# A change to a kernel

A Trainium2 kernel in Tile. Each change is traced through the code before it is run; then its result is given, and at the end why.

## The inputs

From the reference program:

~~~python
D_MODEL = 1024
BATCH = 1
SEQ = 256
DEPTH = 1
CHUNK = 64
MEM_LEN = 256
CONV_DIM = D_MODEL
CONV_WIDTH = 3
SB_HEADS = 16
SB_HEAD_DIM = 64
SB_DIM = SB_HEADS * SB_HEAD_DIM
SB_BLOCK = 128
X_HEADS = 4
X_HEAD_DIM = 256
X_DIM = X_HEADS * X_HEAD_DIM
N_BRANCH = 3
D_FF = 4 * D_MODEL
EPS = 1e-6
IN_SPLITS = [CONV_DIM, CONV_DIM, CONV_DIM, SB_DIM, SB_DIM, SB_DIM, X_DIM, N_BRANCH * D_MODEL]
IN_COLS = int(sum(IN_SPLITS))
DEPTH_2 = 2
FOX_HEADS = 8
FOX_HEAD_DIM = 64
FOX_WIDTH = FOX_HEADS * FOX_HEAD_DIM
RET_HEADS = 4
RET_HEAD_DIM = 128
RET_WIDTH = RET_HEADS * RET_HEAD_DIM
MIX_WIDTH = FOX_WIDTH + RET_WIDTH
IN_COLS_2 = 3 * FOX_WIDTH + FOX_HEADS + 4 * RET_WIDTH
D_FF_2 = 4 * D_MODEL
Q_BLOCK = 128
RET_CHUNK = 128
ROPE_BASE = 10000.0
LN_EPS = 1e-5
GN_EPS = 1e-5
DEEPNORM_ALPHA = (2 * DEPTH_2) ** 0.25
DEEPNORM_BETA = (8 * DEPTH_2) ** -0.25
_drawn_inputs = setup_inputs
def setup_inputs(seed=0):
    out = dict(first_inputs(seed))
    for name, value in second_inputs(seed + 1).items():
        if name != "x":
            out[name + "_2"] = value
    return out
def setup_inputs(seed=0):
    import zlib
    import numpy as np
    out = dict(_drawn_inputs(seed))
    spreads = {}
    factors = {'g_mix': 2.689,
     'g_mem': 8.0,
     'q_norm_g': 8.0,
     'k_norm_g': 8.0,
     'g_mlp': 3.034,
     'ret_gn_g_2': 8.0}
    for name, (base, spread) in spreads.items():
        noise = np.random.default_rng([zlib.crc32(name.encode()), seed]).standard_normal(out[name].shape)
        drawn = base * np.exp(spread * noise) if base else spread * noise
        out[name] = __import__('jax').numpy.asarray(drawn.astype(out[name].dtype))
    for name, factor in factors.items():
        out[name] = (out[name] * factor).astype(out[name].dtype)
    return out
~~~

## The kernel

This version passes the check below. Parts that the changes do not touch are left out, as marked.

~~~python
from contextlib import ExitStack
import numpy as np
import concourse.bass as bass
import concourse.tile as tile
from concourse import mybir
from concourse._compat import with_exitstack
F32 = mybir.dt.float32
F32R = mybir.dt.float32r
BF16 = mybir.dt.bfloat16
AF = mybir.ActivationFunctionType
ALU = mybir.AluOpType
AX = mybir.AxisListType
D = 1024
S = 256
DFF = 4096
NB = 5
RB = 5
WMAX = 2112
EPS = 1e-6
LN_EPS = 1e-5
ALPHA = 4.0 ** 0.25
EXPLN = "natural_log_exp_and_others"
SIGM = "sigmoid_and_others"
SILU = "silu_and_others"
SQ0, SK0, SV0, XQ0, GT0 = 3072, 4096, 5120, 6144, 7168
FQ0, FK0, FV0, FL0, RQ0, RK0, RV0, RG0 = 0, 512, 1024, 1536, 1544, 2056, 2568, 3080
def make_consts():
# ... lines 28 to 57 left out
    c2 = np.concatenate([np.ascontiguousarray(p, dtype=f).reshape(128, -1) for p in parts], 1)
    return c1, np.ascontiguousarray(c2), sel
C2 = {}
_o = 0
for _n, _w in (("neg", 128), ("tri", 256), ("cos", 128), ("sin", 256), ("dec", 512), ("xi", 512), ("zeta", 4)):
    C2[_n] = (_o, _o + _w)
    _o += _w
C2W = _o
def build_plan():
    plan = []
    def wa(key, w, l, c0, n=256):
        plan.append((key, w, l, 0, 8, c0, n))
    def wb(key, w, l, c0, k0):
        plan.append((key, w, l, 128 * k0, 4, c0, 512))
    def mlp(tag, wu, wd, l):
        for n in range(2):
            for j in range(2):
                wb((tag, "up", n, j), wu, l, 512 * n, 4 * j)
        for g in range(2, 8):
            for c in (2 * g, 2 * g + 1):
                wa((tag, "up", c), wu, l, 256 * c)
            for n in range(2):
                wb((tag, "dn", g - 2, n), wd, l, 512 * n, 4 * (g - 2))
        for n in range(2):
            for g in (6, 7):
                wb((tag, "dn", g, n), wd, l, 512 * n, 4 * g)
    for n in range(2):
        for j in range(2):
            wb(("sv", n, j), "w_in", 0, SV0 + 512 * n, 4 * j)
    for i in range(4):
        wa(("sq", i), "w_in", 0, SQ0 + 256 * i)
        wa(("sk", i), "w_in", 0, SK0 + 256 * i)
        wa(("ch", i), "w_in", 0, 256 * i)
        wa(("cc", i), "w_in", 0, 2048 + 256 * i)
        wa(("cb", i), "w_in", 0, 1024 + 256 * i)
    def wbb(key, w, c0):
        for j in range(2):
            wb((*key, j), w, 0, c0, 4 * j)
    for b, wn in ((0, "w_conv_out"), (1, "w_sb_out")):
        for n in range(2):
# ... lines 98 to 107 left out
    for n in range(2):
        for j in range(2):
            wb(("wo", n, j), "w_out", 0, 512 * n, 4 * j)
    mlp("m0", "w_up", "w_down", 0)
    for l in range(2):
        for i in range(2):
            wa((l, "frq", i), "w_in_2", l, FL0 + 264 * i, 264 - 8 * i)
        for j in range(2):
            wb((l, "rk", j), "w_in_2", l, RK0, 4 * j)
        for i in range(2):
            wa((l, "fq", i), "w_in_2", l, FQ0 + 256 * i)
            wa((l, "fk", i), "w_in_2", l, FK0 + 256 * i)
        for j in range(2):
            wb((l, "fv", j), "w_in_2", l, FV0, 4 * j)
        for j in range(2):
            wb((l, "rv", j), "w_in_2", l, RV0, 4 * j)
        for i in range(2):
            wa((l, "rg", i), "w_in_2", l, RG0 + 256 * i)
        for j in range(2):
            for n in range(2):
                wb((l, "wo", n, j), "w_out_2", l, 512 * n, 4 * j)
        mlp(("ml", l), "w_ff1_2", "w_ff2_2", l)
    return plan
def pack_weights(inputs):
    plan = build_plan()
    flat = np.empty(sum(128 * k * n for _, _, _, _, k, _, n in plan), np.float32)
    o = 0
    for _, w, l, r0, k, c0, n in plan:
        for h in range(2):
            r = r0 + 64 * k * h
            m = 64 * k * n
            flat[o:o + m].reshape(128, k // 2, n)[:] = (
                inputs[w][l, r:r + 64 * k, c0:c0 + n].reshape(k // 2, 128, n).transpose(1, 0, 2))
            o += m
    return flat
class Stream:
    def __init__(self, nc, raw_pool, w_pool, flat):
        self.nc, self.raw_pool, self.w_pool, self.flat = nc, raw_pool, w_pool, flat
        self.plan = [(p[0], p[4], p[6]) for p in build_plan()]
        self.dma_i = self.split_i = self.used = self.freed = self.off = 0
        self.raws, self.tiles = {}, {}
        self.main = []
        self.extra = None
        self.extra_used = -1
    def lend(self, pool, last):
        self.extra = (pool, [p[0] for p in self.plan].index(last))
        self.extra_used = -1
    def slot(self, c):
        if self.extra is not None and c <= self.extra[1] and self.extra_used < self.freed:
            return 2
        return 1 if len(self.main) < NB or self.main[-NB] < self.freed else 0
    def room(self):
        c, h = divmod(self.split_i, 2)
        return c < len(self.plan) and (h == 1 or self.slot(c) > 0)
    def load(self, upto=RB):
        while self.dma_i < min(2 * len(self.plan), self.split_i + upto):
            _, k, n = self.plan[self.dma_i // 2]
            m = k * n // 2
            r = self.raw_pool.tile([128, WMAX // 2], F32, tag="raw", name="raw")[:, :m]
            self.nc.sync.dma_start(r, self.flat[self.off:self.off + 128 * m].rearrange("(p m) -> p m", p=128))
            self.off += 128 * m
            self.raws[self.dma_i] = r
            self.dma_i += 1
    def piece(self):
# ... lines 172 to 174 left out
        if h == 0:
# ... lines 176 to 180 left out
            self.tiles[c] = tuple(p.tile([128, WMAX], F32R, tag=t, name=t) for t in ("whi", "wlo"))
# ... lines 182 to 187 left out
    def pump(self, n):
        if self.split_i // 2 - self.used < 3:
            n += 1
        for _ in range(n):
            if self.room():
                self.piece()
    def get(self, key):
        c = self.used
        assert self.plan[c][0] == key, (self.plan[c][0], key)
        while self.split_i < 2 * (c + 1):
            assert self.room()
            self.piece()
        self.used += 1
        _, k, n = self.plan[c]
        return tuple(t[:, :k * n].rearrange("p (k n) -> p k n", n=n) for t in self.tiles.pop(c))
    def free(self, n=1):
        self.freed += n
@with_exitstack
def block_kernel(ctx: ExitStack, tc: tile.TileContext, a: dict, out: bass.AP, upto=None, dbg=None):
    nc = tc.nc
    ctx.enter_context(tc.manual_schedule())
    def pool(stack, name, bufs=1, side="left", space=None):
        kw = {} if space is None else {"space": space}
        return stack.enter_context(tc.tile_pool(name=name, bufs=bufs, side=side, reuse_waits="tile", **kw))
    kp = pool(ctx, "const")
    mh = kp.tile([128, 4], F32, name="mh")
    kp.tile([128, 88], F32, name="pad0")
    ident = kp.tile([128, 128], F32, name="ident")
# ... lines 216 to 218 left out
    rp.tile([128, 96], F32, name="pad1", bufs=1)
    accp = pool(ctx, "acc", 4, space=bass.MemoryType.PSUM)
    psum = ExitStack()
    ctx.push(psum)
    cur_ps = [None]
    sm = pool(ctx, "small", 4, side="right")
    def acc():
        return accp.tile([128, 512], F32, tag="acc", name="acc")
    def psum_mode(banks):
        psum.close()
        cur_ps[0] = (pool(psum, "aux", 4 // banks, space=bass.MemoryType.PSUM), banks)
    def aux():
        assert cur_ps[0][1] == 2
        return cur_ps[0][0].tile([128, 1024], F32, tag="aux", name="aux")
    def bank():
        assert cur_ps[0][1] == 1
        return cur_ps[0][0].tile([128, 512], F32, tag="bank", name="bank")
    psum_mode(2)
    W = Stream(nc, rp, wp, a["wpack"])
    sides = []
    def tick(n=1):
        for g in list(sides):
            if next(g, "end") == "end":
                sides.remove(g)
        W.pump(n)
    def start_side(g, now=True):
        if now:
            if next(g, "end") == "end":
                return
        sides.append(g)
    def finish(gens):
        while any(g in sides for g in gens):
            tick(0)
    def drain_sides():
        while sides:
            tick(0)
    cur_set = [None]
    def act_set(name):
        if cur_set[0] != name:
            nc.scalar.preload_act_table_set(name)
            cur_set[0] = name
    def tt(o, x, y, op):
        nc.vector.tensor_tensor(o, x, y, op=op)
    def stt(o, x, s, y, op0, op1):
        nc.vector.scalar_tensor_tensor(out=o, in0=x, scalar=s, in1=y, op0=op0, op1=op1)
    def split(hi, lo, src):
        nc.scalar.copy(hi, src)
        tt(lo, src, hi.bitcast(F32), ALU.subtract)
    def split_scaled(hi, lo, src, s):
        nc.scalar.mul(hi, src, s)
        stt(lo, src, s, hi.bitcast(F32), ALU.mult, ALU.subtract)
    def mm3(o, lh, ll, rh, rl, first, last):
        nc.tensor.matmul(o, lhsT=lh, rhs=rh, start=first, stop=False, skip_group_check=True)
        nc.tensor.matmul(o, lhsT=lh, rhs=rl, start=False, stop=False, skip_group_check=True)
        nc.tensor.matmul(o, lhsT=ll, rhs=rh, start=False, stop=last, skip_group_check=True)
    def heads(o, q, k):
        hs = [slice(64 * h, 64 * h + 64) for h in range(2)]
        for i, (a, b) in enumerate(((0, 0), (0, 1), (1, 0))):
            for h in range(2):
                nc.tensor.matmul(o[:, h, :], lhsT=q[a][hs[h]], rhs=k[b][hs[h]], start=i == 0, stop=i == 2,
                                 skip_group_check=True)
    def mm(o, l, r, first=True, last=True):
        nc.tensor.matmul(o, lhsT=l, rhs=r, start=first, stop=last, skip_group_check=True)
    def unit_a(o, w, nt, x):
        for k in range(8):
            ns = slice(nt * 128, nt * 128 + 128)
            mm3(o, w[0][:, k, ns], w[1][:, k, ns], x[0][:, k, :], x[1][:, k, :], k == 0, k == 7)
    def unit_b(o, w, t, x, k0=0, first=True, last=True):
        nk = w[0].shape[1]
        ts = slice(t * 128, t * 128 + 128)
        for k in range(nk):
            mm3(o, x[0][:, k0 + k, ts], x[1][:, k0 + k, ts], w[0][:, k, :], w[1][:, k, :],
                first and k == 0, last and k == nk - 1)
    def stream_w(key, x, evict):
        w = W.get(key)
        for nt in range(2):
            p = acc()
            ns = slice(nt * 128, nt * 128 + 128)
            for k in range(8):
                wide = lambda: mm(p.rearrange("p (s t) -> p s t", s=2), w[0][:, k, ns], x[2][:, k], k == 0, k == 7)
                if k < 7:
                    wide()
                mm(p[:, 0:S], w[1][:, k, ns], x[0][:, k, :], False, False)
                if k == 7:
                    wide()
            if nt:
                W.free()
            evict(nt, p.rearrange("p (s t) -> p t s", s=2))
            if not nt:
                tick()
    def stream_a(key, x):
        w = W.get(key)
        p = acc()
        pv = p.rearrange("p (n t) -> p n t", n=2)
        unit_a(pv[:, 0, :], w, 0, x)
        tick()
        unit_a(pv[:, 1, :], w, 1, x)
        W.free()
        return pv
    def stream_b(key, x, evict=None):
        p = [acc(), acc()]
        for j in range(2):
            w = W.get((*key, j))
            for t in range(2):
                unit_b(p[t], w, t, x, 4 * j, j == 0, j == 1)
                if t:
                    W.free()
                if j and evict is not None:
                    evict(t, p[t])
                if not (j and t):
                    tick()
        return p
    xt = ap.tile([128, 2, D], F32, tag="tok8", name="x")
    act_set(EXPLN)
# ... lines 333 to 337 left out
    gmix = ph0.tile([128, D], F32, name="gmix")
# ... lines 339 to 341 left out
    nc.sync.dma_start(xt[:, 1, :], xsrc[:, 1, :])
    W.load()
    nc.gpsimd.memset(mh, -0.5)
    wz = ph0.tile([128, 512], BF16, name="wz")
    nc.vector.memset(wz, 0.0)
    warm = acc()
    for _ in range(13):
        nc.tensor.matmul(warm, lhsT=wz[:, 0:128], rhs=wz, start=True, stop=True)
    def rstd_of(o, ss, n, scale, eps):
        v = sm.tile([128, 4], F32, tag="v", name="v")
        nc.vector.tensor_scalar(v[:, :n], ss, scale, eps, op0=ALU.mult, op1=ALU.add)
        nc.gpsimd.tensor_tensor(o, v[:, :n], mh[:, :n], op=ALU.pow)
    def transposes(o, src, n):
        for k in range(n):
            nc.tensor.transpose(o[:, k * 128:(k + 1) * 128], src[:, k * 128:(k + 1) * 128], ident)
    def to_T(src, xT, t):
        ts = slice(t * 128, t * 128 + 128)
        for h in range(2):
            p = acc()
            transposes(p, src[:, 512 * h:512 * h + 512], 4)
            ks = slice(4 * h, 4 * h + 4)
            split(xT[0][:, ks, ts], xT[1][:, ks, ts], p.rearrange("p (k t) -> p k t", k=4))
    def rms_tok(src, gb, dst):
        ss = sm.tile([128, 1], F32, tag="ss", name="ss")
        rs = sm.tile([128, 1], F32, tag="rs", name="rs")
        nc.scalar.activation(dst, src, AF.Square, accum_out=ss)
        rstd_of(rs, ss, 1, 1.0 / D, EPS)
        stt(dst, src, rs, gb, ALU.mult, ALU.mult)
    def new_xT():
        xT = ap.tile([128, 8, 2, S], F32R, tag="xT", name="xT")
        return xT[:, :, 0, :], xT[:, :, 1, :], xT
    hT = new_xT()
    ht = [ph0.tile([128, D], F32, name=f"ht{t}") for t in range(2)]
    ss = sm.tile([128, 2], F32, tag="ss2", name="ss2", bufs=3)
    rs = sm.tile([128, 1], F32, tag="rs", name="rs")
# ... lines 377 to 384 left out
    W.pump(0)
    to_T(ht[0], hT, 0)
    W.pump(0)
    def h_side():
        rms_tok(xt[:, 1, :], gmix, ht[1])
        yield
        yield
        to_T(ht[1], hT, 1)
        st0.close()
    start_side(h_side())
# ... lines 395 to 397 left out
    def ycur(name):
        return (yp.tile([128, 8, S], F32R, tag="yh", name=name + "h", bufs=2),
                yp.tile([128, 8, S], F32R, tag="yl", name=name + "l", bufs=2))
    v = None
    for n in range(2):
        ws = [W.get(("sv", n, j)) for j in range(2)]
        pp = [acc(), acc()]
        for t, j in ((0, 0), (0, 1), (1, 0), (1, 1)) if n == 0 else ((0, 0), (1, 0), (0, 1), (1, 1)):
            unit_b(pp[t], ws[j], t, hT, 4 * j, j == 0, j == 1)
            if t == 1:
                W.free()
            tick()
            if j == 1:
                if v is None:
                    finish(sides)
                    v = ap.tile([128, 2, D], F32, tag="tok8", name="v")
                nc.scalar.copy(v[:, t, 512 * n:512 * n + 512], pp[t])
    st1 = ExitStack()
    sp = pool(st1, "sb", side="right")
    smask = sp.tile([128, 768], F32, name="smask")
    dmask = sp.tile([128, 128], F32, name="dmask")
    nc.gpsimd.dma_start(smask, a["c1"][:, 128:896])
    nc.gpsimd.dma_start(dmask, a["c1"][:, 896:1024])
    qs = tuple(sp.tile([128, 2, S], F32R, name=f"q{i}") for i in range(2))
    kb = tuple(sp.tile([128, 2, S], F32R, name=f"kb{i}") for i in range(2))
    u = sp.tile([128, 2 * (S + 2)], F32, name="u").rearrange("p (n s) -> p n s", n=2)
    cw = sp.tile([128, 8, 3], F32, name="cw")
    sp.tile([128, 96], F32, name="pad2")
# ... lines 426 to 429 left out
    def sb_pair(g, nt, delay, gap):
        for _ in range(delay):
# ... lines 432 to 435 left out
        e = sp.tile([128, 768], F32, tag="e", name="e")
        r = sp.tile([128, 768], F32, tag="r", name="r", bufs=2)
# ... lines 438 to 450 left out
        for _ in range(gap):
# ... lines 452 to 457 left out
        pt = sp.tile([128, 2, 384], F32, tag="pt", name="pt")
        nc.scalar.copy(pt, p[:, 0:768].rearrange("p (h c) -> p h c", h=2))
        for _ in range(3):
# ... lines 461 to 469 left out
    for i in range(4):
# ... lines 471 to 479 left out
        chs = sp.tile([128, 2, S], F32, tag="chs", name="chs")
# ... lines 481 to 484 left out
        cv = sp.tile([128, 2, S], F32, tag="cv", name="cv")
# ... lines 486 to 495 left out
    merged = mp.tile([128, 2, D], F32, name="merged")
    def gate(b, n, dst):
        def evict(t, p):
            act_set(SIGM)
            nc.scalar.activation(dst[:, t, :], p, AF.Sigmoid)
        stream_b(("gate", b, n), hT, evict)
        tick()
    gst = ExitStack()
    gp = pool(gst, "gate")
    for n in range(2):
        sg = gp.tile([128, 2, 512], F32, tag="sg", name="sg")
# ... lines 507 to 515 left out
    def mem_side():
        gm = mtp.tile([128, D], F32, name="gmem")
        nc.sync.dma_start(gm, a["g_mem"][0].partition_broadcast(128))
        mt = [mtp.tile([128, D], F32, name=f"mem{t}") for t in range(2)]
        for t in range(2):
            nc.sync.dma_start(mt[t], a["mem"][0, t * 128:(t + 1) * 128, :])
        for _ in range(4):
            yield
        mn = [mtp.tile([128, D], F32, name=f"mn{t}") for t in range(2)]
# ... lines 525 to 532 left out
    for n in range(2):
        ns = slice(512 * n, 512 * n + 512)
        sg = gp.tile([128, 2, 512], F32, tag="sg", name="sg")
        gate(1, n, sg)
        def evict(t, p):
            tt(sg[:, t, :], p, sg[:, t, :], ALU.mult)
            tt(merged[:, t, ns], merged[:, t, ns], sg[:, t, :], ALU.add)
# ... lines 540 to 545 left out
    gq = xp.tile([128, S], F32, name="gq")
    gk = xp.tile([128, S], F32, name="gk")
# ... lines 548 to 550 left out
    def qk_prep(p, g, tag):
        n = [xp.tile([128, 2, S], F32, tag="n" + tag, name="n" + tag, bufs=2) for _ in range(2)]
        ss = sm.tile([128, 4], F32, tag="xss", name="xss")
        rs = sm.tile([128, 4], F32, tag="xrs", name="xrs")
        at = [(t, c, slice(S * c, S * c + S)) for t in range(2) for c in range(2)]
        for i, (t, c, cs) in enumerate(at):
            nc.scalar.activation(n[c][:, t, :], p[t][:, cs], AF.Square, accum_out=ss[:, i:i + 1])
        rstd_of(rs, ss, 4, 1.0 / S, EPS)
        for i, (t, c, cs) in enumerate(at):
            stt(n[c][:, t, :], p[t][:, cs], rs[:, i:i + 1], g, ALU.mult, ALU.mult)
        return n
    def qk_T(n, tag):
        pT = aux()
        for d in range(2):
            for t in range(2):
                nc.tensor.transpose(pT[:, 256 * d + 128 * t:256 * d + 128 * t + 128], n[:, t, 128 * d:128 * d + 128], ident)
        r = tuple(xp.tile([128, 2, S], F32R, tag=f"T{tag}{i}", name=f"T{tag}{i}") for i in range(2))
        split(r[0], r[1], pT[:, 0:512].rearrange("p (d t) -> p d t", d=2))
        return r
    def x_head(h, box):
# ... lines 571 to 585 left out
        for q in range(2):
            qsl = slice(128 * q, 128 * q + 128)
            for d in range(2):
                mm3(s[:, q, :], qT[0][:, d, qsl], qT[1][:, d, qsl], kT[0][:, d, :], kT[1][:, d, :], d == 0, d == 1)
        box[f"s{c}"] = True
        mx = sm.tile([128, 2], F32, tag="mx", name="mx")
        nc.vector.tensor_reduce(mx, s, AX.X, ALU.max)
        nc.vector.tensor_scalar(mx, mx, -0.0625, None, op0=ALU.mult)
        yield
        e = xp.tile([128, 2, S], F32, tag="nk", name="e", bufs=2)
        su = sm.tile([128, 2], F32, tag="su", name="su")
# ... lines 597 to 609 left out
        P = tuple(xp.tile([128, 2, S], F32R, tag=f"P{i}", name=f"P{i}") for i in range(2))
        split(P[0], P[1], pT[:, 0:512].rearrange("p (d t) -> p d t", d=2))
        yield
        while "v" not in box:
            yield
        yield
        vv = [x[:, :, S * c:S * c + S] for x in box["v"]]
        o = aux()[:, 0:512].rearrange("p (d q) -> p d q", d=2)
        for d in range(2):
            ds = slice(128 * d, 128 * d + 128)
            for m in range(2):
                mm3(o[:, d, :], vv[0][:, m, ds], vv[1][:, m, ds], P[0][:, m, :], P[1][:, m, :], m == 0, m == 1)
        split(ox[0][:, 2 * h:2 * h + 2, :], ox[1][:, 2 * h:2 * h + 2, :], o)
    for h in range(2):
        box = {}
        p = stream_b(("xk", h), memT)
        box["kn"] = qk_prep(p, gk, "k")
        sides.extend(x_head(2 * h + c, box) for c in range(2))
        tick()
        p = stream_b(("xq", h), hT)
        box["qn"] = qk_prep(p, gq, "q")
        tick()
        p = stream_b(("xv", h), memT)
        vv = tuple(xp.tile([128, 2, 512], F32R, tag=f"v{i}", name=f"v{i}") for i in range(2))
        for t in range(2):
            split(vv[0][:, t, :], vv[1][:, t, :], p[t])
        box["v"] = vv
        tick()
    gst.close()
    g2 = pool(yst, "g2").tile([128, 2, D], F32, name="g2")
# ... lines 640 to 645 left out
    x1 = ap.tile([128, 2, D], F32, tag="tok8", name="x1")
    for t in range(2):
        nc.sync.dma_start(x1[:, t, :], xsrc[:, t, :])
    gmlp = np1.tile([128, D], F32, name="gmlp")
    nc.sync.dma_start(gmlp, a["g_mlp"][0].partition_broadcast(128))
    mT = ycur("mT")
    def proj_quad(chunks, x, half, before=None, orders=((0, 1, 2, 3), (0, 1, 2, 3))):
        ws = [(W.get(key), n, j) for key, n, j in chunks]
        for t in range(2):
            pp = [bank(), bank()]
            seen = set()
            for i, c in enumerate(orders[t]):
                w, n, j = ws[c]
                if before is not None and i == 2 and t == 0:
                    before()
                unit_b(pp[n], w, t, x, 4 * j, n not in seen, n in seen)
                if t == 1:
                    W.free()
                if n in seen:
                    half(t, n, pp[n])
                seen.add(n)
                tick(1)
    def rms_half(t, n, bank, xtok, gb, dst, xT, cell):
        ns = slice(512 * n, 512 * n + 512)
        if n == 0:
            cell[t] = sm.tile([128, 2], F32, tag="ss2", name="ss2", bufs=3)
        tt(xtok[:, t, ns], bank, xtok[:, t, ns], ALU.add)
        nc.scalar.activation(dst[:, ns], xtok[:, t, ns], AF.Square, accum_out=cell[t][:, n:n + 1])
        if n == 1:
            ss = sm.tile([128, 1], F32, tag="ss", name="ss")
            rs = sm.tile([128, 1], F32, tag="rs", name="rs")
            tt(ss, cell[t][:, 0:1], cell[t][:, 1:2], ALU.add)
            rstd_of(rs, ss, 1, 1.0 / D, EPS)
            stt(dst, xtok[:, t, :], rs, gb, ALU.mult, ALU.mult)
            sides.append(late_T(dst, xT, t))
    def late_T(src, xT, t):
        for _ in range(3):
            yield
        to_T(src, xT, t)
    def merge_half(t, n, bank):
        ns = slice(512 * n, 512 * n + 512)
        tt(g2[:, t, ns], bank, g2[:, t, ns], ALU.mult)
        tt(merged[:, t, ns], merged[:, t, ns], g2[:, t, ns], ALU.add)
        sides.append(late_half(t, n))
    def late_half(t, n):
        yield
        p = acc()
        transposes(p, merged[:, t, 512 * n:512 * n + 512], 4)
        ks, ts = slice(4 * n, 4 * n + 4), slice(128 * t, 128 * t + 128)
        split(mT[0][:, ks, ts], mT[1][:, ks, ts], p.rearrange("p (k t) -> p k t", k=4))
    h2T = new_xT()
    h2 = [np1.tile([128, D], F32, name=f"h2_{t}") for t in range(2)]
    cell = {}
    psum_mode(1)
    proj_quad([(("wy", 2, n, j), n, j) for n in range(2) for j in range(2)], ox, merge_half)
    proj_quad([(("wo", n, j), n, j) for n in range(2) for j in range(2)], mT,
              lambda t, n, bank: rms_half(t, n, bank, x1, gmlp, h2[t], h2T, cell), lambda: finish(list(sides)))
    yst.close()
    def mlp(tag, xT, half, on_start):
        st = ExitStack()
        tmp = lambda: hp.tile([128, D], F32, tag="r", name="r", bufs=2)
        hp = pool(st, "mlp" + str(tag))
        W.lend(pool(st, "wts" + str(tag)), (tag, "dn", 7, 1))
        hid = {}
        def new_hid(g):
            hid[g] = tuple(hp.tile([128, 4, S], F32R, tag=f"hid{i}", name=f"hid{i}", bufs=3) for i in range(2))
        def relu2(dst, src):
            nc.scalar.activation(dst, src, AF.Relu)
            nc.scalar.activation(dst, dst, AF.Square)
        def tok_side(t, r):
            yield
            yield
            yield
            ts = slice(t * 128, t * 128 + 128)
            for g in range(2):
                p = acc()
                transposes(p, r[:, 512 * g:512 * g + 512], 4)
                split(hid[g][0][:, :, ts], hid[g][1][:, :, ts], p.rearrange("p (k t) -> p k t", k=4))
        ws = [(n, j, W.get((tag, "up", n, j))) for n in range(2) for j in range(2)]
        new_hid(0)
        new_hid(1)
        for t in range(2):
            p = [bank(), bank()]
            r = hp.tile([128, D], F32, tag="r", name="r", bufs=2)
            for n, j, w in ws:
                unit_b(p[n], w, t, xT, 4 * j, j == 0, j == 1)
                if t == 1:
                    W.free()
                if j:
                    relu2(r[:, 512 * n:512 * n + 512], p[n])
                    if n:
                        sides.append(tok_side(t, r))
                tick(1)
            if t == 0:
                on_start(st)
        pd = None
        def down(g, n, t, w):
            unit_b(pd[t][n], w, t, hid[g], 0, g == 0, g == 7)
        for g in range(2, 8):
            new_hid(g)
            for cc in range(2):
                r = hp.tile([128, D], F32, tag="r", name="r", bufs=2)
                rv = r[:, 0:512].rearrange("p (n t) -> p n t", n=2)
                stream_w((tag, "up", 2 * g + cc), xT,
                         lambda nt, h: nc.vector.tensor_reduce(rv[:, nt, :], h, AX.X, ALU.add))
                relu2(rv, rv)
                split(hid[g][0][:, 2 * cc:2 * cc + 2, :], hid[g][1][:, 2 * cc:2 * cc + 2, :], rv)
                tick()
            if pd is None:
                pd = [[bank(), bank()] for _ in range(2)]
            for n in range(2):
                w = W.get((tag, "dn", g - 2, n))
                for t in range(2):
                    down(g - 2, n, t, w)
                    if t == 1:
                        W.free()
                    tick()
        ws = [(W.get((tag, "dn", g, n)), g, n) for n in range(2) for g in (6, 7)]
        for t in range(2):
            for w, g, n in ws:
                down(g, n, t, w)
                if t == 1:
                    W.free()
                if g == 7:
                    half(t, n, pd[t][n], tmp)
                tick(1)
        W.extra = None
        st.close()
    x2T = [None]
    def res_half(t, n, bank, tmp):
        if x2T[0] is None:
            x2T[0] = new_xT()
        ns = slice(512 * n, 512 * n + 512)
        tt(x1[:, t, ns], bank, x1[:, t, ns], ALU.add)
        if n == 1:
            sides.append(late_T(x1[:, t, :], x2T[0], t))
    b2 = ExitStack()
    selst = ExitStack()
    c2s = {}
    def open_b2(st):
        st4.close()
        cp = pool(b2, "c2", 4, side="right")
        for nm, sh, dt in (("sel", [128, 8, 128], F32R), ("chl", [128, S], F32R), ("cst", [128, C2W], F32),
                           ("gnp", [128, 2, 4], F32), ("pad3", [128, 36], F32)):
            c2s[nm] = cp.tile(sh, dt, name=nm, bufs=1)
        for nm, sh in (("bf", [128, 8]), ("fy", [128, 2, 8]), ("fa", [128, 2, 8])):
            c2s[nm] = cp.tile(sh, F32, name=nm, bufs=1)
        c2s["small"] = cp
        selr = pool(selst, "selr", side="right").tile([128, 8, 128], F32, name="selr")
# ... lines 795 to 797 left out
        nc.vector.memset(c2s["chl"].bitcast(F32), 0.0)
        sides.append(sel_side(selr))
    def sel_side(selr):
        for _ in range(6):
            yield
        nc.scalar.copy(c2s["sel"], selr)
        selst.close()
    mlp("m0", h2T, res_half, open_b2)
    if upto == 1:
        drain_sides()
        for t in range(2):
            nc.sync.dma_start(out[0, t * 128:(t + 1) * 128, :], x1[:, t, :])
        b2.close()
        return
    sel, chl, gnp = c2s["sel"], c2s["chl"], c2s["gnp"]
    def cc_(n):
        return c2s["cst"][:, C2[n][0]:C2[n][1]]
    def ln_half(t, n, bank, xtok, gb, bb, xT, cell, tmp, fin=None):
        ns = slice(512 * n, 512 * n + 512)
        if n == 0:
            cell[t] = c2s["small"].tile([128, 2], F32, tag="lsum", name="lsum")
        nc.vector.scalar_tensor_tensor(out=xtok[:, t, ns], in0=xtok[:, t, ns], scalar=ALPHA, in1=bank, op0=ALU.mult,
                                       op1=ALU.add, accum_out=cell[t][:, n:n + 1])
        if n == 0:
            return
        nm = c2s["small"].tile([128, 1], F32, tag="nm", name="nm")
        ss = sm.tile([128, 1], F32, tag="ss", name="ss")
        rs = sm.tile([128, 1], F32, tag="rs", name="rs")
        nc.vector.tensor_scalar(nm, cell[t][:, 0:1], cell[t][:, 1:2], -1.0 / D, op0=ALU.add, op1=ALU.mult)
        sq, z = tmp(), tmp()
        nc.scalar.activation(sq, xtok[:, t, :], AF.Square, bias=nm, accum_out=ss)
        stt(z, xtok[:, t, :], nm, gb, ALU.add, ALU.mult)
        rstd_of(rs, ss, 1, 1.0 / D, LN_EPS)
        for h in range(2):
            hs = slice(512 * h, 512 * h + 512)
            stt(xtok[:, t, hs], z[:, hs], rs, bb[:, hs], ALU.mult, ALU.add)
            if fin is not None:
                fin(t, hs)
        if fin is None:
            sides.append(late_T(xtok[:, t, :], xT, t))
    xtok = x1
    xT = x2T[0]
    for l in range(2):
        st = ExitStack()
        p2 = pool(st, f"mix{l}")
        def T(shape, dt, tag, bufs=1):
            return p2.tile(shape, dt, tag=tag, name=tag, bufs=bufs)
        bf = c2s["bf"]
        nc.gpsimd.dma_start(bf, a["b_forget_2"][l].partition_broadcast(128))
        mix = (T([128, 8, S], F32R, "mixh"), T([128, 8, S], F32R, "mixl"))
        qr = T([128, 2, 512], F32, "ta")
        kr = T([128, 2, 512], F32, "tb")
        fy = c2s["fy"]
        def rotary(dst, src, t):
            nh = src.shape[1] // 128
            x4 = src.rearrange("p (h c d) -> p h c d", h=nh, c=2)
            cos = cc_("cos")[:, 64 * t:64 * t + 64]
            sin = cc_("sin")[:, 128 * t:128 * t + 128].rearrange("p (c d) -> p c d", c=2)
            tmp = T([128, 512], F32, "on", 2)[:, 0:128 * nh]
            d4 = dst.rearrange("p (h c d) -> p h c d", h=nh, c=2)
            t4 = tmp.rearrange("p (h c d) -> p h c d", h=nh, c=2)
            tt(d4, x4, cos.unsqueeze(1).unsqueeze(1).to_broadcast([128, nh, 2, 64]), ALU.mult)
            tt(t4, x4[:, :, ::-1, :], sin.unsqueeze(1).to_broadcast([128, nh, 2, 64]), ALU.mult)
            tt(dst, dst, tmp, ALU.add)
        ws = [W.get((l, "frq", 0)), W.get((l, "frq", 1)), W.get((l, "rk", 0)), W.get((l, "rk", 1))]
        for t in range(2):
            pk = bank()
            for i in range(2):
                p = bank()
                unit_b(p[:, 0:264 - 8 * i], ws[i], t, xT)
                if t:
                    W.free()
                if i == 0:
                    tt(fy[:, t, :], p[:, 0:8], bf, ALU.add)
                rotary(qr[:, t, 256 * i:256 * i + 256], p[:, 8 - 8 * i:264 - 8 * i], t)
                tick(1)
            unit_b(pk, ws[2], t, xT, 0, True, False)
            if t:
                W.free()
            tick(1)
            unit_b(pk, ws[3], t, xT, 4, False, True)
            if t:
                W.free()
            rotary(kr[:, t, :], pk, t)
            tick(1)
        psum_mode(2)
        kz = T([128, 4, 128], F32, "kz")
# ... lines 885 to 892 left out
        def csum_side():
            yield
            yield
            p = acc()
            mm(p[0:8, 0:256], fa[:, 0, :], cc_("tri"), True, False)
            mm(p[0:8, 128:256], fa[:, 1, :], cc_("tri")[:, 0:128], False, True)
            for r in (0, 64):
                nc.scalar.copy(chl[r:r + 8, :], p[0:8, 0:256])
                tt(chl[r + 32:r + 40, :], p[0:8, 0:256], chl[0:8, :].bitcast(F32), ALU.subtract)
# ... lines 902 to 905 left out
        def ret_qk_side():
            yield
            yield
            for src, dst in ((kr, rkT), (qr, rqT)):
                for t in range(2):
                    p = acc()
                    transposes(p, src[:, t, :], 4)
                    pv = p.rearrange("p (h t) -> p h t", h=4)
                    nc.scalar.copy(dst[:, :, 128 * t:128 * t + 128], pv)
                    if t and src is qr:
                        tt(qx, pv, cc_("xi").rearrange("p (h t) -> p h t", h=4), ALU.mult)
                    yield
            for t in range(2):
                p = acc()
                ts = slice(128 * t, 128 * t + 128)
                for h in range(4):
                    mm(p[:, 128 * h:128 * h + 128], rkT[:, h, ts], rqT[:, h, ts])
                tt(inr[:, t, :], p, cc_("dec"), ALU.mult)
                yield
        sides.append(csum_side())
        sides.append(ret_qk_side())
        fst = ExitStack()
        fp = pool(fst, f"fox{l}", side="right")
        fqs = tuple(fp.tile([128, 2, S], F32R, name=f"fq{i}") for i in range(2))
        fkb = tuple(fp.tile([128, 2, S], F32R, name=f"fk{i}") for i in range(2))
        fv = [None]
        fox = []
        def fox_pair(g, nt, z_at, e_at, t_at, pv_at):
# ... lines 934 to 946 left out
            mx = c2s["small"].tile([128, 4], F32, tag="fmx", name="fmx")
# ... lines 948 to 953 left out
            e = fp.tile([128, 2, 384], F32, tag="fe", name="fe")
            su = c2s["small"].tile([128, 4], F32, tag="fsu", name="fsu")
# ... lines 956 to 970 left out
            pt = fp.tile([128, 2, 384], F32, tag="fpt", name="fpt", bufs=2)
# ... lines 972 to 976 left out
            for h in range(2):
# ... lines 978 to 980 left out
                mm(oo[:, 128:256], fv[0][:, 1, c:c + 64], pt[:, h, 0:128], False, True)
            split(mix[0][:, pair, :], mix[1][:, pair, :], o[:, 0:256])
        for i in range(2):
            p = stream_a((l, "fq", i), xT)
            split_scaled(fqs[0], fqs[1], p, 0.125)
            tick()
            p = stream_a((l, "fk", i), xT)
            split(fkb[0], fkb[1], p)
            tick()
            for nt in range(2):
                fox.append(fox_pair(i, nt, *((0, 1, 4, 9), (0, 4, 7, 10), (1, 3, 6, 8), (4, 6, 8, 10))[2 * i + nt]))
            sides.extend(fox[-2:])
        def val(key, dst):
            pp = [acc(), acc()]
            for j in range(2):
                w = W.get((l, key, j))
                for t in range(2):
                    unit_b(pp[t], w, t, xT, 4 * j, j == 0, j == 1)
                    if t:
                        W.free()
                    if j:
                        nc.scalar.copy(dst[:, t, :], pp[t])
                    tick()
        fv[0] = T([128, 2, 512], F32, "ta")
        val("fv", fv[0])
# ... lines 1006 to 1008 left out
        def ret_side():
            p = acc()
            for h in range(4):
                hs = slice(128 * h, 128 * h + 128)
# ... lines 1013 to 1015 left out
            ons = []
            ps = [acc(), acc()]
            for t in range(2):
                for h in range(4):
                    hs = slice(128 * h, 128 * h + 128)
                    mm(ps[t][:, hs], inr[:, t, hs], rv[:, t, hs], h == 0, t == 0)
            for h in range(4):
                hs = slice(128 * h, 128 * h + 128)
                mm(ps[1][:, hs], qx[:, h, :], stt_[:, hs], False, True)
            for t in range(2):
                p = ps[t]
                bst = c2s["small"].tile([128, 4, 6], F32, tag="gst", name="gst")
                mv = c2s["small"].tile([128, 4, 2], F32, tag="gmv", name="gmv")
                rs = c2s["small"].tile([128, 4], F32, tag="grs", name="grs")
# ... lines 1030 to 1035 left out
                for h in range(4):
                    hs = slice(128 * h, 128 * h + 128)
                    nc.vector.tensor_scalar(on[:, hs], p[:, hs], mv[:, h, 0:1], rs[:, h:h + 1],
                                            op0=ALU.subtract, op1=ALU.mult)
                ons.append(on)
            yield
            yield
            for t in range(2):
                p = acc()
                transposes(p, ons[t], 4)
                nc.scalar.copy(onT[:, :, 128 * t:128 * t + 128], p.rearrange("p (h t) -> p h t", h=4))
                if t == 0:
                    yield
            while "s1" not in rgs:
                yield
            for i in range(2):
                s = rgs[f"s{i}"]
                hs = slice(2 * i, 2 * i + 2)
                for c in range(2):
                    h = 2 * i + c
                    stt(s[:, c, :], s[:, c, :], gnp[:, l, h:h + 1], onT[:, h, :], ALU.mult, ALU.mult)
                split(mix[0][:, 4 + 2 * i:6 + 2 * i, :], mix[1][:, 4 + 2 * i:6 + 2 * i, :], s)
        rgs = {}
        rgt = T([128, 4, S], F32, "rkT")
        ret = ret_side()
        sides.append(ret)
        for i in range(2):
            p = stream_a((l, "rg", i), xT)
            s = rgt[:, 2 * i:2 * i + 2, :]
            act_set(SILU)
            nc.scalar.activation(s, p, AF.Silu)
            rgs[f"s{i}"] = s
            tick()
        nT = [None]
        cellm, cellf = {}, {}
        def mix_half(t, n, bank):
            if nT[0] is None:
                nT[0] = new_xT()
            ln_half(t, n, bank, xtok, gb, bb, nT[0], cellm,
                    lambda: lp.tile([128, D], F32, tag="tmp", name="tmp", bufs=2))
        finish(fox)
        fst.close()
        psum_mode(1)
        lst = ExitStack()
        lp = pool(lst, f"ln1_{l}", side="right")
        gb = lp.tile([128, D], F32, name="gb")
        bb = lp.tile([128, D], F32, name="bb")
        nc.gpsimd.dma_start(gb, a["ln1_g_2"][l].partition_broadcast(128))
        nc.gpsimd.dma_start(bb, a["ln1_b_2"][l].partition_broadcast(128))
        proj_quad([((l, "wo", n, j), n, j) for j in range(2) for n in range(2)], mix, mix_half,
                  lambda: finish([ret]), ((0, 1, 2, 3), (0, 2, 1, 3)))
        lastl = l == 1
        gb2 = [None, None]
        def on_start(s2):
            q = pool(s2, f"lnp{l}")
            gb2[0] = q.tile([128, D], F32, name="gb2")
            gb2[1] = q.tile([128, D], F32, name="bb2")
            nc.gpsimd.dma_start(gb2[0], a["ln2_g_2"][l].partition_broadcast(128))
            nc.gpsimd.dma_start(gb2[1], a["ln2_b_2"][l].partition_broadcast(128))
        nT2 = [None]
        def mlp_half(t, n, bank, tmp):
            if lastl:
                ln_half(t, n, bank, xtok, gb2[0], gb2[1], None, cellf, tmp,
                        lambda t, hs: nc.sync.dma_start(out[0, t * 128:(t + 1) * 128, hs], xtok[:, t, hs]))
                return
            if nT2[0] is None:
                nT2[0] = new_xT()
            ln_half(t, n, bank, xtok, gb2[0], gb2[1], nT2[0], cellf, tmp)
        st.close()
        lst.close()
        mlp(("ml", l), nT[0], mlp_half, on_start)
        xT = nT2[0]
    drain_sides()
    b2.close()
_SMALL = ["x", "mem", "g_mix", "g_mem", "q_norm_g", "k_norm_g", "g_mlp", "ln1_g_2", "ln1_b_2", "ln2_g_2", "ln2_b_2",
          "b_forget_2"]
def lay_out(inputs):
    inputs = {n: np.asarray(v) for n, v in inputs.items()}
    arrays = {n: np.ascontiguousarray(inputs[n]) for n in _SMALL}
    arrays["conv_w"] = np.ascontiguousarray(inputs["conv_w"][0].reshape(3, 8, 128).transpose(2, 1, 0))
    arrays["ret_gn_g_2"] = np.ascontiguousarray(inputs["ret_gn_g_2"].transpose(2, 0, 1))
    arrays["c1"], arrays["c2"], arrays["sel"] = make_consts()
    arrays["wpack"] = pack_weights(inputs)
    return arrays
def kernel(**inputs):
    import concourse.bacc as _bacc
    from concourse.bass_utils import run_bass_kernel_spmd as _run
    nc = _bacc.Bacc("TRN2", target_bir_lowering=False, num_devices=1)
    arrays, args = {}, {}
    for name, arr in lay_out(inputs).items():
        arrays[f"in_{name}_dram"] = arr
        args[name] = nc.dram_tensor(f"in_{name}_dram", arr.shape, mybir.dt.from_np(arr.dtype), kind="ExternalInput").ap()
    out = nc.dram_tensor("out_0_dram", (1, S, D), F32, kind="ExternalOutput").ap()
    with tile.TileContext(nc) as tc:
        block_kernel(tc, args, out)
    r = _run(nc, [arrays], core_ids=[0])
    return r.results[0]["out_0_dram"]
~~~

## The check

Each version is built for the chip and then run in the instruction-level simulator with its race detector on. The run must end, and the outputs must be finite and agree with the reference within bounds. A version can fail by a data race, a semaphore race, a deadlock, NaN or inf, wrong values, a read of memory that it has not written, or a refusal by the build. The simulator fills memory that was never written with NaN and refuses most reads of bytes that still belong to an earlier tile. Tile gives a tile its slot at its first write; tiles of one tag take their slots in the order in which the code first writes them, while other ready work may be reordered; a deadlock over slots is found when the kernel is built. The race detector takes semaphore waits and drains, with what follows from them, as order. Queue order serves between TensorE's matmuls and transposes, except in the row-tile case below; on another engine it does not order a compute instruction's write after an earlier compute instruction's read, whatever the distance. It also counts as data races, when nothing orders them, two engines on one PSUM bank and 32-partition quadrant, reads included; two matmuls from different row tiles of one tiling mode into one bank and quadrant; and two Pool instructions in which different Q7 cores both read or both write the same 16 partitions, the cores being counted from each operand's start partition. A wait on an engine's compute instruction covers its earlier compute instructions. Most reads of SBUF or PSUM bytes last written under another tensor's name are refused, padding included.

## Change 1, to the kernel above

~~~diff
--- before.py
+++ after.py
@@ -70,9 +70,10 @@
     def wb(key, w, l, c0, k0):
         plan.append((key, w, l, 128 * k0, 4, c0, 512))
     def mlp(tag, wu, wd, l):
-        for n in range(2):
-            for j in range(2):
-                wb((tag, "up", n, j), wu, l, 512 * n, 4 * j)
+        for j in range(2):
+            wb((tag, "up", 0, j), wu, l, 0, 4 * j)
+        for c in (2, 3):
+            wa((tag, "up", c), wu, l, 256 * c)
         for g in range(2, 8):
             for c in (2 * g, 2 * g + 1):
                 wa((tag, "up", c), wu, l, 256 * c)
@@ -283,10 +284,12 @@
         for k in range(8):
             ns = slice(nt * 128, nt * 128 + 128)
             mm3(o, w[0][:, k, ns], w[1][:, k, ns], x[0][:, k, :], x[1][:, k, :], k == 0, k == 7)
-    def unit_b(o, w, t, x, k0=0, first=True, last=True):
+    def unit_b(o, w, t, x, k0=0, first=True, last=True, mid=None):
         nk = w[0].shape[1]
         ts = slice(t * 128, t * 128 + 128)
         for k in range(nk):
+            if mid is not None and 2 * k == nk:
+                mid()
             mm3(o, x[0][:, k0 + k, ts], x[1][:, k0 + k, ts], w[0][:, k, :], w[1][:, k, :],
                 first and k == 0, last and k == nk - 1)
     def stream_w(key, x, evict):
@@ -354,9 +357,9 @@
     def transposes(o, src, n):
         for k in range(n):
             nc.tensor.transpose(o[:, k * 128:(k + 1) * 128], src[:, k * 128:(k + 1) * 128], ident)
-    def to_T(src, xT, t):
+    def to_T(src, xT, t, halves=(0, 1)):
         ts = slice(t * 128, t * 128 + 128)
-        for h in range(2):
+        for h in halves:
             p = acc()
             transposes(p, src[:, 512 * h:512 * h + 512], 4)
             ks = slice(4 * h, 4 * h + 4)
@@ -677,11 +680,16 @@
             tt(ss, cell[t][:, 0:1], cell[t][:, 1:2], ALU.add)
             rstd_of(rs, ss, 1, 1.0 / D, EPS)
             stt(dst, xtok[:, t, :], rs, gb, ALU.mult, ALU.mult)
-            sides.append(late_T(dst, xT, t))
-    def late_T(src, xT, t):
-        for _ in range(3):
-            yield
-        to_T(src, xT, t)
+            sides.append(late_T(dst, xT, t, t == 1))
+    def late_T(src, xT, t, halves=False):
+        for _ in range(2 if halves else 3):
+            yield
+        if not halves:
+            to_T(src, xT, t)
+            return
+        for h in range(2):
+            to_T(src, xT, t, (h,))
+            yield
     def merge_half(t, n, bank):
         ns = slice(512 * n, 512 * n + 512)
         tt(g2[:, t, ns], bank, g2[:, t, ns], ALU.mult)
@@ -717,31 +725,28 @@
             yield
             yield
             ts = slice(t * 128, t * 128 + 128)
-            for g in range(2):
-                p = acc()
-                transposes(p, r[:, 512 * g:512 * g + 512], 4)
-                split(hid[g][0][:, :, ts], hid[g][1][:, :, ts], p.rearrange("p (k t) -> p k t", k=4))
-        ws = [(n, j, W.get((tag, "up", n, j))) for n in range(2) for j in range(2)]
+            p = acc()
+            transposes(p, r, 4)
+            split(hid[0][0][:, :, ts], hid[0][1][:, :, ts], p.rearrange("p (k t) -> p k t", k=4))
+        ws = [W.get((tag, "up", 0, j)) for j in range(2)]
         new_hid(0)
-        new_hid(1)
         for t in range(2):
-            p = [bank(), bank()]
+            p = bank()
             r = hp.tile([128, D], F32, tag="r", name="r", bufs=2)
-            for n, j, w in ws:
-                unit_b(p[n], w, t, xT, 4 * j, j == 0, j == 1)
+            for j, w in enumerate(ws):
+                unit_b(p, w, t, xT, 4 * j, j == 0, j == 1, (lambda: tick(0)) if j and not t else None)
                 if t == 1:
                     W.free()
                 if j:
-                    relu2(r[:, 512 * n:512 * n + 512], p[n])
-                    if n:
-                        sides.append(tok_side(t, r))
+                    relu2(r[:, 0:512], p)
+                    sides.append(tok_side(t, r))
                 tick(1)
             if t == 0:
                 on_start(st)
         pd = None
         def down(g, n, t, w):
             unit_b(pd[t][n], w, t, hid[g], 0, g == 0, g == 7)
-        for g in range(2, 8):
+        for g in range(1, 8):
             new_hid(g)
             for cc in range(2):
                 r = hp.tile([128, D], F32, tag="r", name="r", bufs=2)
@@ -751,6 +756,8 @@
                 relu2(rv, rv)
                 split(hid[g][0][:, 2 * cc:2 * cc + 2, :], hid[g][1][:, 2 * cc:2 * cc + 2, :], rv)
                 tick()
+            if g == 1:
+                continue
             if pd is None:
                 pd = [[bank(), bank()] for _ in range(2)]
             for n in range(2):
@@ -812,7 +819,7 @@
     sel, chl, gnp = c2s["sel"], c2s["chl"], c2s["gnp"]
     def cc_(n):
         return c2s["cst"][:, C2[n][0]:C2[n][1]]
-    def ln_half(t, n, bank, xtok, gb, bb, xT, cell, tmp, fin=None):
+    def ln_half(t, n, bank, xtok, gb, bb, xT, cell, tmp, fin=None, soon=False):
         ns = slice(512 * n, 512 * n + 512)
         if n == 0:
             cell[t] = c2s["small"].tile([128, 2], F32, tag="lsum", name="lsum")
@@ -834,7 +841,7 @@
             if fin is not None:
                 fin(t, hs)
         if fin is None:
-            sides.append(late_T(xtok[:, t, :], xT, t))
+            sides.append(late_T(xtok[:, t, :], xT, t, soon and t == 1))
     xtok = x1
     xT = x2T[0]
     for l in range(2):
@@ -1072,7 +1079,7 @@
             if nT[0] is None:
                 nT[0] = new_xT()
             ln_half(t, n, bank, xtok, gb, bb, nT[0], cellm,
-                    lambda: lp.tile([128, D], F32, tag="tmp", name="tmp", bufs=2))
+                    lambda: lp.tile([128, D], F32, tag="tmp", name="tmp", bufs=2), soon=True)
         finish(fox)
         fst.close()
         psum_mode(1)
~~~

### Trace

**Step 1. The hunks.**
- `build_plan.mlp`: the `up` columns 512:1024 move from `("up", 1, j)` to `("up", 2)` and `("up", 3)`, each k=8, n=256. This touches the `wpack` order and the `whi`/`wlo` slots.
- `unit_b`: an optional `mid()` runs at `2 * k == nk`.
- `to_T`: takes a list of halves, one `acc` bank each.
- `rms_half`, `late_T`: for t=1, two yields, then one half per tick, from `h2[1]` into `h2T`.
- `mlp` opening: one `bank()` per t, `r[:, 0:512]` only, `tok_side` fills `hid[0]` only, `tick(0)` inside (t=0, j=1). The g loop starts at 1.
- `if g == 1: continue` skips `down`.
- `ln_half`, `mix_half`: `soon=True` selects the halves form for t=1.

**Step 2. Do the plan and the gets agree?** The plan gives up(0,0), up(0,1), up 2, up 3, up 4, up 5, dn(0,0), and so on. `mlp` gets (up,0,0), (up,0,1), then `2 * g + cc` = 2, 3 at g=1, then 4, 5 and `dn, g - 2` at g=2. The assert in `get` holds. Each new chunk is 8 × 256 = 2048 ≤ `WMAX` 2112. Frees come in get order: two at t=1, then one per `stream_w`. The opening holds two chunks instead of four, against `NB = 5` plus the lent pool. `piece` is partly left out; the printed `room` admits only slots already freed.

**Step 3. Values.** `hid[1]` must hold hidden columns 512:1024, feature-major. At g=1, cc=0 covers 512:768 into `hid[1][:, 0:2, :]` and cc=1 covers 768:1024 into `[:, 2:4, :]`, each through `relu2` and `split`. `down(1, ...)` pairs these with `w_down` rows from 128 × 4 = 512. `hid[0]` comes from `transposes(p, r, 4)`, which reads `r[:, 0:512]`, exactly what `relu2(r[:, 0:512], p)` wrote. The upper half of that `r` is neither written nor read.

**Step 4. Is the t=1 part of `xT` written before it is read?** Ticks are counted from the last `half(1, 1, ...)` of `proj_quad`.
- Tick 1, end of `proj_quad`: first yield.
- Tick 2, after (t=0, j=0): second yield.
- Tick 3, `mid` at k=2 of (t=0, j=1), nk=4: `to_T` half 0 writes `xT[:, 0:4, 128:256]`.
- Tick 4, after (t=0, j=1): half 1 writes `xT[:, 4:8, 128:256]`.

(t=1, j=0) reads k 0:4 and (t=1, j=1) reads k 4:8, both after tick 4. `stream_w` at g=1 reads all tokens later still. For t=0 the plain `late_T` fires at t=1, i=2 of `proj_quad`, ahead of `mlp`. In the `mix_half` case the order (0, 2, 1, 3) also puts `half(1, 1)` at i=3, so the same count applies in both layers.

**Step 5. Does `on_start` close the source too early?** `open_b2` calls `st4.close()`; the line that creates `st4` is left out. Whatever it holds, `on_start(st)` follows tick 4, and tick 4 emits the last read of `h2[1]`. The generator only ends at tick 5. In the layer case the source is `xtok`, which `st.close()` and `lst.close()` do not hold. `sel_side` joins after tick 4, yields at ticks 5 to 10 and closes `selst` at tick 11, within g=2; `mlp` opens no right-side pool in that span.

**Step 6. Transposes inside an open accumulation group.** Tick 3 places four fp32 transposes between k=1 and k=2 of the group in `p = bank()`. The Trainium skill, "PSUM — Partial Sum Buffer", states that clearing of the written-bits covers only the 2 KiB bank that holds the output. The transposes write an `accp` tile, live alongside `p` and so in another bank, which leaves the bits of `p` set. In the `split` that follows, the VectorE subtract reads `hi`, so it waits for the ScalarE copy and the two never share the bank.

**Step 7. Tag `r`, `bufs=2`: is there a slot cycle?** Tiles are r0 (t=0), r1 (t=1), r2 (g=1, cc=0), r3 (cc=1).
- `tok_side(0)` yields at ticks 4, 5, 6 and transposes r0 at tick 7.
- `tok_side(1)` yields at ticks 6, 7, 8 and transposes r1 at tick 9.
- Tick 7 is `if not nt: tick()` in the first `stream_w`, which comes after `evict(0, ...)`.

So the `tensor_reduce` that first writes r2 is written before the last read of r0, whose slot it needs. It must wait for the TensorE transposes of r0. The question is whether those transposes depend on the reduce.

They need `relu2` of r0, emitted before tick 4, and an `acc` slot. The `acc` sequence (4 bufs) is P, Q (t=0 `to_T`), A, B (halves), C (nt=0), D (transposes of r0), E (nt=1), F (cc=1, nt=0), G (transposes of r1). C replaces P and D replaces Q, whose `split` stands ahead of the reduce on VectorE. On TensorE, D follows the matmuls into C, whose weights were split inside or before `W.get`. Nothing on that path waits for the reduce, so D completes, r0 is released and the reduce runs; the subtract of D follows it.

For r3 the reduce from F needs the slot of r1 or r2. G replaces C, whose only reader is the reduce into r2, which is earlier on VectorE and free to finish as shown. No cycle forms.

**Step 8. Tags `hid0`/`hid1`, `bufs=3`.** First writes come as `hid[0]` at tick 7, `hid[1]` between ticks 7 and 8, `hid[2]` at g=2: three slots. `hid[0]` is complete at tick 9, before `down(0, ...)` at the end of g=2. `hid[3]` is first written after all four `down(0, n, t)` calls. At g=7, `hid[7]` follows `down(4)` of g=6, with 5 and 6 live.

**Step 9. Tag `bank`, 4 slots.** The opening takes two banks in place of four. `pd` takes all four at the end of g=2, by which point `relu2` has read both `p` tiles. `continue` at g=1 leaves `pd` as None and avoids `g - 2 = -1`. `first` is still `g == 0` and `last` is `g == 7`, each `pd[t][n]` in its own bank.

**Step 10. Unchanged callers and space.** `res_half` and `mlp_half` pass no flag, so `late_T` keeps three yields and the next layer's three ticks at t=0 bring it out before t=1. No tile grows and no pool is added. The new `stream_w` calls use the operand shapes and engines of g ≥ 2: float32r matmuls into PSUM and a VectorE reduce with one PSUM input.

**Step 11. Weighing.** No fault was followed to a failure. The tightest read is (t=1, j=0) and (t=1, j=1) on `xT`, closed by `(lambda: tick(0)) if j and not t`, which brings half 1 out at tick 4. The riskiest new access is the reduce into r2 ahead of the read of r0; the `p = acc()` in `tok_side` takes Q's slot, which no later instruction holds, and that closes it. A slot deadlock there or in the left-out `piece` remains the residual risk. The version is expected to pass.

Verdict before the run: it passes the check (chance of passing: 85 in 100).

### Result

The version passed the check. It also gave the right result on a Trainium2 chip.

## Why change 1 passed

A near version read memory that it had not written, or went out of bounds:

~~~text
RuntimeError: Attempt to read data for sbuf tensor xT_3515 (id: 400) accessed memory that's potentially conflicting with
  - xT_120 (line 372, id: 16)
~~~

From that version to this one (the hunks that bear on the fault; 3 others are left out):

~~~diff
--- before.py
+++ after.py
@@ -285,8 +285,10 @@
             ns = slice(nt * 128, nt * 128 + 128)
             mm3(o, w[0][:, k, ns], w[1][:, k, ns], x[0][:, k, :], x[1][:, k, :], k == 0, k == 7)
-    def unit_b(o, w, t, x, k0=0, first=True, last=True):
+    def unit_b(o, w, t, x, k0=0, first=True, last=True, mid=None):
         nk = w[0].shape[1]
         ts = slice(t * 128, t * 128 + 128)
         for k in range(nk):
+            if mid is not None and 2 * k == nk:
+                mid()
             mm3(o, x[0][:, k0 + k, ts], x[1][:, k0 + k, ts], w[0][:, k, :], w[1][:, k, :],
                 first and k == 0, last and k == nk - 1)
@@ -356,7 +358,7 @@
         for k in range(n):
             nc.tensor.transpose(o[:, k * 128:(k + 1) * 128], src[:, k * 128:(k + 1) * 128], ident)
-    def to_T(src, xT, t):
+    def to_T(src, xT, t, halves=(0, 1)):
         ts = slice(t * 128, t * 128 + 128)
-        for h in range(2):
+        for h in halves:
             p = acc()
             transposes(p, src[:, 512 * h:512 * h + 512], 4)
@@ -679,9 +681,14 @@
             rstd_of(rs, ss, 1, 1.0 / D, EPS)
             stt(dst, xtok[:, t, :], rs, gb, ALU.mult, ALU.mult)
-            sides.append(late_T(dst, xT, t))
-    def late_T(src, xT, t):
-        for _ in range(3):
-            yield
-        to_T(src, xT, t)
+            sides.append(late_T(dst, xT, t, t == 1))
+    def late_T(src, xT, t, halves=False):
+        for _ in range(2 if halves else 3):
+            yield
+        if not halves:
+            to_T(src, xT, t)
+            return
+        for h in range(2):
+            to_T(src, xT, t, (h,))
+            yield
     def merge_half(t, n, bank):
         ns = slice(512 * n, 512 * n + 512)
@@ -728,5 +735,5 @@
             r = hp.tile([128, D], F32, tag="r", name="r", bufs=2)
             for j, w in enumerate(ws):
-                unit_b(p, w, t, xT, 4 * j, j == 0, j == 1)
+                unit_b(p, w, t, xT, 4 * j, j == 0, j == 1, (lambda: tick(0)) if j and not t else None)
                 if t == 1:
                     W.free()
~~~

The weak place is the t=1 read of `h2T` in the shortened `mlp` opening. The deciding rule comes from the code and the check. A side generator advances one step per `tick`, its write must be emitted before the matmul that reads it, and most reads of bytes last written under another tile's name, a matmul's included, are refused.

The old opening had four ticks at t=0, so the three-yield `late_T` ran `to_T` on the third of them, before t=1. The new opening has two. In the near version, `for _ in range(3): yield` uses the last tick of `proj_quad` and both t=0 ticks. The `unit_b` at (t=1, j=0) then reads `xT[:, 0:4, 128:256]` one tick before `to_T` writes it. This fits the message: `xT_3515` is likely `h2T`, and `xT_120` is likely `hT`, the earlier tile of tag `xT`.

Here `range(2 if halves else 3)` removes one yield and `(lambda: tick(0)) if j and not t else None` adds one tick. Half 0 is written at tick 3 and half 1 at tick 4, both before t=1. By count, either edit alone would also put each write before its read (not run). No chip run of the near version is shown; there it would likely read the earlier tile's values.

The trace in hindsight. Step 4 decided it; ticks 1 to 4 recount correctly, and the near run confirms that risk.

Step 10 is false in "three ticks at t=0": that loop has four `tick(1)` calls, and `to_T` comes out on the third. Step 2 is false in "admits only slots already freed": `len(self.main) < NB` and `extra_used = -1` also admit slots never used. Neither changes the outcome.

Steps 2 and 7 leaned on the left-out `piece`, step 5 on the left-out creation of `st4`, and step 7 assumed `acc` slots rotate in order. The pass settles the doubts over a slot cycle on `r` and in `piece`: the build found none.

To carry over. When a change removes `tick` calls between a side generator's `sides.append` and the first reader of what it writes, count its yields against the remaining ticks. Confirm that each write is emitted before the matmul that reads those bytes.
